# A change to a kernel

A Trainium2 kernel in Tile. Each change is traced through the code before it is run; then its result is given, and at the end why.

## The inputs

From the reference program:

~~~python
D_MODEL = 1024
BATCH = 1
SEQ = 128
DEPTH = 2
DEC_BATCH = 1
DEC_SEQ = 512
PAST_LEN = 128
GRID_W = 64
N_AB = (DEPTH + 1) // 2
N_C = DEPTH // 2
MLA_HEADS = 8
QK_NOPE_DIM = 64
QK_ROPE_DIM = 32
V_HEAD_DIM = 64
Q_LORA_RANK = 384
KV_LORA_RANK = 256
ROPE_BASE = 10000.0
ROPE_AXIS_DIM = QK_ROPE_DIM // 2
Q_BLOCK = 128
ATTN_SCALE = (QK_NOPE_DIM + QK_ROPE_DIM) ** -0.5
GMLP_GROUPS = 8
GMLP_CHUNK = 128
GMLP_WIDTH = D_MODEL // 2
GMLP_GROUP_DIM = GMLP_WIDTH // GMLP_GROUPS
QA_END = Q_LORA_RANK
KVA_END = QA_END + KV_LORA_RANK
KPE_END = KVA_END + QK_ROPE_DIM
IN_AB = KPE_END + 2 * GMLP_WIDTH
MIX_AB = MLA_HEADS * V_HEAD_DIM + GMLP_WIDTH
POOL_WINDOWS = (2, 4, 8, 16)
POOL_GROUP_DIM = D_MODEL // len(POOL_WINDOWS)
D_FF = 4 * D_MODEL
N_MOD = 6
EPS = 1e-6
kernel_name = 'hybrid_mla_gmlp_pool_diffusion_step'
_first_inputs = setup_inputs
_narrow_inputs = setup_inputs
~~~

The reference program's inputs, by name, type and shape:

~~~text
x_prompt: float32 [1, 128, 1024]
x_sample: float32 [1, 512, 1024]
cache_ckv: float32 [1, 1, 128, 256]
cache_kpe: float32 [1, 1, 128, 32]
c: float32 [1, 1024]
c_ctx: float32 [1024]
w_mod: float32 [2, 1024, 6144]
b_mod: float32 [2, 6144]
norm1_g: float32 [2, 1024]
norm2_g: float32 [2, 1024]
w_in_ab: float32 [1, 1024, 1696]
q_a_g: float32 [1, 384]
kv_a_g: float32 [1, 256]
w_q_b: float32 [1, 384, 768]
w_kv_b: float32 [1, 256, 1024]
gmlp_v_g: float32 [1, 512]
w_spatial: float32 [1, 8, 128, 128]
b_spatial: float32 [1, 8, 128]
w_out_ab: float32 [1, 1024, 1024]
w_pool: float32 [1, 4, 256, 256]
pool_scale: float32 [1, 1024]
w_ff1: float32 [2, 1024, 4096]
w_ff2: float32 [2, 4096, 1024]
final_g: float32 [1024]
~~~

## The kernel

This version passes the check below. Parts that the changes do not touch are left out, as marked.

~~~python
from contextlib import ExitStack
import numpy as np
import concourse.bass as bass
import concourse.tile as tile
from concourse import mybir
from concourse._compat import with_exitstack
from concourse.masks import make_identity
F32 = mybir.dt.float32
F32R = mybir.dt.float32r
AF = mybir.ActivationFunctionType
ALU = mybir.AluOpType
AX = mybir.AxisListType
PSUM = bass.MemoryType.PSUM
DRAM = bass.MemoryType.DRAM
D = 1024
KD = D // 128
NS, NP = 512, 128
T = NS + NP
NT = T // 128
NH = 8
NOPE, ROPE, VD = 64, 32, 64
RQ, RKV = 384, 256
GW = 512
FF = 4096
FB = 4
NFB = FF // (128 * FB)
PAST = 128
NKEY = PAST + T
EPS = 1e-6
SCALE = float((NOPE + ROPE) ** -0.5)
# ... lines 31 to 40 stand in the diff
KV_LAG = 1
KV_AT = {0: 0, 2: 3, 5: 6}
def segs(c):
    out = []
    if c[0] < NS:
        out.append((c[0], min(c[1], NS), 0))
    if c[1] > NS:
        out.append((max(c[0], NS), c[1], 1))
    return out
def run_gen(g):
    for _ in g:
        pass
class Background:
    def __init__(self):
        self.q = []
    def add(self, g):
        self.q.append(g)
    def step(self, n=1):
        while n > 0 and self.q:
            try:
                if next(self.q[0]) == "stop":
                    return
                n -= 1
            except StopIteration:
                self.q.pop(0)
    def drain(self):
        while self.q:
            self.step(1 << 30)
class Weights:
    def __init__(self, nc, raw):
        self.nc, self.raw = nc, raw
        self.items, self.loaded, self.done = [], 0, 0
        self.raw_live, self.raw_cap, self.tiles, self.live, self.cap = 0, RAWB, {}, 0, 0
        self.raws = {}
        self.slots = None
        self.caps = {}
        self.lo = nc.vector
        self.own = {}
# ... lines 79 to 81 left out
    def add(self, key, loads, size, use=None):
        self.items.append((key, loads, size, use))
    def loads(self):
        while self.loaded < len(self.items):
            key, loads, size, use = self.items[self.loaded]
            self.raw_cap = self.caps.get(key, self.raw_cap)
            if self.raw_live + len(loads) > self.raw_cap:
                return
            ts = []
            for src, shape in loads:
                t = self.raw.tile([128, 1024], F32, tag="raw", name="raw")
                n = int(np.prod(shape))
                v = t[:, 0:n]
                if len(shape) == 2:
                    v = v.rearrange("p (k n) -> p k n", k=shape[0])
                self.nc.sync.dma_start(out=v, in_=src)
                ts.append(t)
            self.raw_live += len(loads)
            self.raws[self.loaded] = ts
            self.loaded += 1
    def pump(self, n=1):
        if self.skip:
            self.skip = False
            return
        while n > 0 and self.done < len(self.items):
            key, loads, size, use = self.items[self.done]
            own = self.own.get(key)
            if use is None and own is None and self.live >= self.cap or key == self.hold:
                return
            self.loads()
            if self.done not in self.raws:
                return
            ts = self.raws.pop(self.done)
            if use is None:
                if own is None:
                    w = self.slots.tile([128, 2, 1024], F32R, tag="w", name="w")
                    self.live += 1
                else:
                    w = own()
                r = ts[0][:, 0:size]
                self.nc.scalar.activation(out=w[:, 0, 0:size], in_=r, func=AF.Copy)
                lo = self.nc.gpsimd if key[0] in self.slow else self.lo
                lo.tensor_tensor(
                    out=w[:, 1, 0:size], in0=r, in1=w[:, 0, 0:size].bitcast(F32), op=ALU.subtract
                )
                self.tiles[key] = w
                rest = None
            else:
                rest = use(ts)
            self.done += 1
            for f in self.later:
                f[0] -= 1
            self.flush(0)
            if rest:
                self.skip = False
                d = self.done
                self.pump()
                rest()
                self.skip = self.done > d
            self.used(len(loads))
            n -= 1
    def used(self, n):
        self.raw_live -= n
        self.loads()
    def flush(self, n=1 << 30):
        due = [f for f in self.later if f[0] <= n]
        self.later = [f for f in self.later if f[0] > n]
        for f in due:
            f[1]()
    def need(self, key):
        while key not in self.tiles:
            self.skip = False
            d = self.done
            self.pump(1)
            assert self.done > d, (key, self.items[self.done][0], self.live)
        return self.tiles[key]
    def free(self, key):
        del self.tiles[key]
        self.live -= key not in self.own
@with_exitstack
def body(ctx, tc, a):
    nc = tc.nc
    mm = nc.tensor.matmul
    act = nc.scalar.activation
    vec = nc.vector
    enter = ctx.enter_context
    enter(tc.manual_schedule())
    def pool(name, bufs, side=None, space=None):
# ... lines 170 to 172 left out
        if space is not None:
            kw["space"] = space
        s = ExitStack()
        p = s.enter_context(tc.tile_pool(name=name, bufs=bufs, **kw))
# ... lines 177 to 180 left out
    rawp, s_raw = pool("rawp", RAWB)
    sc, s_sc = pool("sc", 5)
    dr, s_dr = pool("dr", 1, space=DRAM)
    psa, s_psa = pool("psa", 1, space=PSUM)
    st = Weights(nc, rawp)
    bg = Background()
    def hl(hi, lo, src):
        act(out=hi, in_=src, func=AF.Copy)
        vec.tensor_tensor(out=lo, in0=src, in1=hi.bitcast(F32), op=ALU.subtract)
# ... lines 190 to 196 left out
    ones = const.tile([128, 1], F32, name="ones")
# ... lines 198 to 211 left out
    vec.tensor_scalar(out=sl, in0=sl, scalar1=1.0, scalar2=None, op0=ALU.add)
# ... lines 213 to 215 left out
    vec.tensor_tensor(out=cs[:, :, 0:2], in0=cvec, in1=sl, op=ALU.mult)
    modc = {}
# ... lines 218 to 235 left out
    def mod_end(l, g):
        ps = mod_ps.pop((l, g))
        row = sc.tile([128, 512], F32, tag="modrow", name="modrow", bufs=1)
# ... lines 239 to 254 left out
        modc[l, j] = m
# ... lines 256 to 273 left out
    mod0_row = sc.tile([128, 512], F32, tag="modrow", name="mod0_row", bufs=1)
# ... lines 275 to 281 left out
        ps = mod0_ps[:, half]
# ... lines 283 to 294 left out
    def mod0_cols(f, p):
        row = rows0.pop(f)
# ... lines 297 to 316 left out
    def vmod_use(l, j, k):
        def use(ts):
            if k == 0:
                mod_ps[l, j] = [rawp.tile([128, 1024], F32, tag="raw", name=f"acc{c}") for c in range(2)]
            acc, raw = mod_ps[l, j], ts[0]
# ... lines 322 to 334 left out
    def vmod_sum(l, j):
        acc = mod_ps.pop((l, j))
        ps = psa.tile([128, 512], F32, tag="mod", name="mod_ps")
# ... lines 338 to 342 left out
        row = sc.tile([128, 512], F32, tag="modrow", name="modrow", bufs=1)
        vec.tensor_copy(row, ps)
        mod_ps[l, j] = row
    def vmod_end(l, j):
        row = mod_ps.pop((l, j))
        pt = psa.tile([128, 4, 4, 32], F32, tag="mod", name="vmod_pt")
        for i in range(4):
            nc.tensor.transpose(pt[:, i, :, :].rearrange("p q n -> p (q n)"), row[:, tok(i)], ident)
        m = const.tile([128, 8, 2], F32, name=f"mod{l}{j}")
        for h in range(2):
            b = V["b_mod", l][:, 8 * j + 4 * h:8 * j + 4 * h + 4]
            vec.tensor_tensor(
                out=m[:, 4 * h:4 * h + 4, :], in0=pt[:, :, 2 * h:2 * h + 2, 0],
                in1=b.unsqueeze(2).to_broadcast([128, 4, 2]), op=ALU.add,
            )
        mod_done(l, j, m)
    def vmods(l):
        for j in range(6):
            for k in range(KD):
                w = a["w_mod"][l, k * 128:(k + 1) * 128, j * 1024:(j + 1) * 1024]
                yield ("mod", l, j, k), [(w, (1024,))], 0, vmod_use(l, j, k)
            yield None
    def tok(t):
        return slice(t * 128, (t + 1) * 128)
# ... lines 367 to 388 left out
    st.hold = ("mod", 0, 1, 0)
# ... lines 390 to 393 left out
    def add_w1(l, b):
        k = 0
        while k < KD:
            n = 1 if (l, b) == (0, 0) and k < 4 else 2
            W1.add(("w1", l, b, k))
            st.add(("w1", l, b, k), [(rows(a["w_ff1"][l], k, n, b * 512, 512), (n, 512))], n * 512)
            k += n
    def add_w2(l, b):
        for k in range(FB):
            r = (b * FB + k) * 128
            st.add(("w2", l, b, k), [(a["w_ff2"][l, r:r + 128, :], (1024,))], 1024)
    for l in range(2):
        add_w1(l, 0)
        vm = vmods(1)
        for b in range(1, NFB + 1):
# ... lines 409 to 412 left out
            if l == 0:
                ws, st.items[n0:] = st.items[n0:], []
                for i, w in enumerate(ws):
                    st.items.append(w)
                    v = next(vm, None) if VM_AT[0] <= 8 * b + i < VM_AT[1] else None
                    if v:
                        st.items.append(v)
                        st.caps.setdefault(v[0], RAWB - 2)
    def new_x():
        hs = [xp.tile([128, 4, T], F32, tag="X", name=f"x{i}") for i in range(2)]
# ... lines 423 to 430 left out
    tq = right.tile([128, 2, T], F32, name="tq")
    junk = tq.rearrange("p a t -> p (a t)")[:, 0:1024]
    xr = right.tile([128, KD, T], F32, tag="vn", name="xr")
# ... lines 434 to 443 left out
    st.loads()
    def rsqrt_cols(ss, n, dim, nm, scale=1.0):
        y, t, v = (sc.tile([128, 8], F32, tag="m", name=nm + i, bufs=10)[:, 0:n] for i in "ytv")
        vec.tensor_scalar(out=v, in0=ss, scalar1=1.0 / dim, scalar2=EPS, op0=ALU.mult, op1=ALU.add)
        act(out=y, in_=v, func=AF.Sqrt)
        vec.reciprocal(y, y)
        vec.tensor_tensor(out=t, in0=y, in1=v, op=ALU.mult)
        vec.scalar_tensor_tensor(out=t, in0=t, scalar=-0.5, in1=y, op0=ALU.mult, op1=ALU.mult)
        vec.scalar_tensor_tensor(out=y, in0=t, scalar=1.5, in1=y, op0=ALU.add, op1=ALU.mult)
        if scale != 1.0:
            vec.tensor_scalar(out=y, in0=y, scalar1=scale, scalar2=None, op0=ALU.mult)
        return y
    def subtiles(c):
        n = c[1] - c[0]
        out = [(o, 0) for o in range(0, n - 127, 128)]
        if n % 128:
            out.append((n - 128, 128 - n % 128))
        return out
    def spread(R, y, c):
        for j, (o, skip) in enumerate(subtiles(c)):
            mm(
# ... lines 465 to 467 left out
    class Norm:
        n_made = 0
        def __init__(self, x, c, eng=None):
            self.x, self.c, self.n = x, c, c[1] - c[0]
            self.eng = eng or nc.gpsimd
            self.wait, self.pairs = [], None
            Norm.n_made += 1
            self.seen, self.last = 0, []
            self.nm = f"nrm{Norm.n_made}"
            self.psum = lambda: psa.tile([128, 512], F32, tag="a", name="R_ps")
        def new(self, nm):
            return sc.tile([128, 332], F32, tag="n", name=nm)[:, 0:self.n]
        def square(self, k):
            if self.pairs is None:
                q = self.new("sq")
            else:
                if self.seen % 2 == 0:
                    self.pairs.append(new_hc("sq").bitcast(F32))
                q = self.pairs[-1][:, self.seen % 2, 0:self.n]
            act(out=q, in_=self.x[k][:, self.c[0]:self.c[1]], func=AF.Square)
            self.add()
# ... lines 489 to 495 stand in the diff
            else:
                self.last.append(q)
        def add(self):
            for q in self.wait:
                self.eng.tensor_tensor(out=self.acc, in0=self.acc, in1=q, op=ALU.add)
            self.wait = []
# ... lines 502 to 512 stand in the diff
            spread(self.R, y, self.c)
            yield
    def new_hc(nm):
        return hp.tile([128, 2, HW], F32R, tag="h", name=nm)
    def new_h(nm):
        return hp.tile([128, T], F32R, tag="h", name=nm)
    def norm_h(N, s, sh, H):
        x, c = N.x, N.c
        yield from N.rest()
        ts = []
        for k in range(KD + 1):
            if k < KD:
                t = N.new("ht")
                ts.append(t)
                H.append(new_hc(f"h{k}"))
                for c0, c1, m in segs(c):
                    v = slice(c0 - c[0], c1 - c[0])
                    vec.scalar_tensor_tensor(
                        out=t[:, v], in0=x[k][:, c0:c1], scalar=s[:, k, m:m + 1], in1=N.R[:, v],
                        op0=ALU.mult, op1=ALU.mult,
                    )
                    act(out=H[k][:, 0, v], in_=t[:, v], func=AF.Identity, bias=sh[:, k, m:m + 1])
            if k:
                for c0, c1, m in segs(c):
                    v = slice(c0 - c[0], c1 - c[0])
                    vec.scalar_tensor_tensor(
                        out=H[k - 1][:, 1, v], in0=ts[k - 1][:, v], scalar=sh[:, k - 1, m:m + 1],
                        in1=H[k - 1][:, 0, v].bitcast(F32), op0=ALU.add, op1=ALU.subtract,
                    )
                yield
    wk, s_wk = pool("wk0", 4, side="right")
    st.slow = SLOW
    st.slots, st.cap = wk, 4
    for k in range(2):
        st.own["wkv", k] = lambda k=k: wkv_t[k]
    C0 = ((0, 332), (332, T))
# ... lines 549 to 551 left out
    vec.tensor_scalar(out=b1, in0=V["b_mod", 0][:, 8:16], scalar1=1.0, scalar2=None, op0=ALU.add)
# ... lines 553 to 556 left out
    spread(misc[:, 0:NP], rx[:, 4:], (NS, T))
    H = [(new_h(f"hh{k}"), new_h(f"hl{k}")) for k in range(KD)]
    s, sh = modc[0, 1, "s"], modc[0, 0]
    def first_h(k):
        for c0, c1, m, R in ((0, NS, 0, Rx), (NS, T, 1, misc[:, 0:NP])):
            hi, lo = (t[:, c0:c1] for t in H[k])
            xv, b = xr[:, k, c0:c1], sh[:, k, m:m + 1]
            vec.scalar_tensor_tensor(
                out=xv, in0=x[k][:, c0:c1], scalar=s[:, k, m:m + 1], in1=R, op0=ALU.mult, op1=ALU.mult
# ... lines 566 to 570 left out
    def low(k, m):
        c0, c1 = (0, NS) if m == 0 else (NS, T)
        vec.scalar_tensor_tensor(
            out=H[k][1][:, c0:c1], in0=xr[:, k, c0:c1], scalar=sh[:, k, m:m + 1],
            in1=H[k][0][:, c0:c1].bitcast(F32), op0=ALU.add, op1=ALU.subtract,
        )
    def mm3(ps, st_, mv, first, last):
        mm(ps, lhsT=st_[0], rhs=mv[0], start=first, stop=False)
        mm(ps, lhsT=st_[0], rhs=mv[1], start=False, stop=False)
        mm(ps, lhsT=st_[1], rhs=mv[0], start=False, stop=last)
    def z_block(nm, items, n, pre=None):
        ps = [psp.tile([128, 512], F32, tag="z", name=f"{nm}_ps") for _ in range(NT)]
        for k0, nk in items:
            w = st.need((nm, k0))
            for k in range(k0, k0 + nk):
# ... lines 586 to 588 left out
                for t in range(NT):
                    mm3(
                        ps[t][:, 0:n],
                        (H[k][0][:, tok(t)], H[k][1][:, tok(t)]),
# ... lines 593 to 596 left out
                    if t == 2:
                        bg.step(2)
            st.free((nm, k0))
            if k0 != items[-1][0]:
                st.pump(2)
# ... lines 602 to 605 left out
    ps_kv = [psp.tile([128, 512], F32, tag="z", name="kv_ps") for _ in range(NT)]
    def kv_step(k):
# ... lines 608 to 611 left out
        for t in range(NT):
            mm3(
                ps_kv[t][:, 0:n],
                (H[k][0][:, tok(t)], H[k][1][:, tok(t)]),
# ... lines 616 to 619 left out
        if k == k0 + kv_k[k0] - 1:
            st.free(("kv", k0))
    st.pump(2)
    for f in range(KD + KV_LAG):
        if f < KD:
            if f < KD - 1:
                while f + 1 not in rows0:
                    st.pump()
# ... lines 628 to 631 left out
        if f + 1 in KV_AT:
            st.pump()
# ... lines 634 to 637 left out
    st.pump(2)
    kvt = right.tile([128, 6, RKV + 128], F32, tag="vn", name="kvt")
    nc.sync.dma_start(out=kvt[:, 0, 0:RKV], in_=a["cache_ckv"])
    xs = dr.tile([128, KD, T], F32, name="xs")
# ... lines 642 to 654 left out
    def kv_post():
        nc.sync.dma_start(out=a["new_kpe"], in_=kpe[:, NT, :])
        rot = sc.tile([128, 332], F32, tag="n", name="rot")[:, 0:256].rearrange("p (a t f) -> p a t f", a=2, t=4)
        vec.tensor_tensor(out=rot[:, 0], in0=kpe[:, 1:5, :], in1=kcs[:, 0], op=ALU.mult)
# ... lines 659 to 663 left out
        vec.tensor_tensor(out=kpe[:, 1:5, :], in0=rot[:, 0], in1=rot[:, 1], op=ALU.add)
# ... lines 665 to 711 left out
    bg.drain()
# ... lines 713 to 752 left out
    bg.drain()
# ... lines 754 to 759 left out
            junk = sc.tile([128, 512], F32, tag="modrow", name="junk5", bufs=1)
# ... lines 761 to 773 left out
    Q, last = [], []
    def late(*now):
        for lo, t, hi in last:
# ... lines 777 to 802 left out
    bg.drain()
# ... lines 804 to 814 left out
        vec.scalar_tensor_tensor(out=u, in0=p, scalar=V["b_s"][:, g:g + 1], in1=u, op0=ALU.add, op1=ALU.mult)
# ... lines 816 to 830 left out
    for hp_ in range(NH // 2):
        for c0 in (0, 384):
# ... lines 833 to 842 left out
            for e in range(2):
                r = slice(64 * e, 64 * e + 64)
                hi, lo = (t[r, 2 * hp_ + e, c0:c0 + 384] for t in kT)
# ... lines 846 to 865 left out
    at, s_at = pool("at", 1, side="right")
# ... lines 867 to 869 left out
    PTp = rawp.tile([128, 2, 128], F32, tag="raw", name="PTp")
    O, G = {}, {}
    cell = {}
# ... lines 873 to 879 left out
        ps = ps_s.tile([128, 2, 512], F32, tag="s", name="s_ps")
# ... lines 881 to 898 left out
        cell[i] = ps
# ... lines 900 to 903 left out
        ps = cell[i]
# ... lines 905 to 911 left out
        cell[i] = (v, m)
# ... lines 913 to 929 left out
        cell[i] = (P, m)
# ... lines 931 to 955 left out
    def transposes(i):
        kind, h, t = steps[i]
        todo = []
        if kind == "s":
            P = cell.pop(i)[0]
            part = PT[h % 2].rearrange("p t j n -> p (t j n)")
            for j in range(5):
# ... lines 963 to 966 left out
                if b % 4 == 3:
                    v = slice((b - 3) * 128, (b + 1) * 128)
                    todo.append((part[:, v], cell["pt"]))
            return todo
        pt = t_bank()
        if kind == "p":
            P = cell.pop(i)[0]
            for e in range(2):
                nc.tensor.transpose(pt[:, tok(e)], P[:, tok(e)], ident)
            todo.append((PTp, pt[:, 0:256].rearrange("p (j n) -> p j n", j=2)))
        else:
            G[h] = [new_hc(f"g{h}{ci}") for ci in range(2)]
# ... lines 979 to 983 left out
            for src, c0, c1 in ((pt, 0, 384), (p2, 384, T)):
                for ci, c in enumerate(C0):
                    a0, a1 = max(c0, c[0]), min(c1, c[1])
                    if a0 < a1:
                        hi, lo = (G[h][ci][:, i_, a0 - c[0]:a1 - c[0]] for i_ in range(2))
                        late.append((hi, lo, src[:, a0 - c0:a1 - c0]))
            cell["late"] = late
        return todo
    events = {}
    def pair(ps, n, j, p_, first, last):
        for e in range(2):
            rhs = PT[e][:, :, j, :] if n == NS else PTp[:, e, :]
            mm(
                ps[64 * e:64 * e + 64, 0:n], lhsT=vv[:, j, 2 * p_ + e, :], rhs=rhs,
                start=first, stop=last, tile_position=(0, 64 * e),
            )
    def heads_out(p_, ps, t0, n):
        o = out_tiles(p_)
        los = []
        for ci, c in enumerate(C0):
            a0, a1 = max(t0, c[0]), min(t0 + n, c[1])
            if a0 < a1:
                src = ps[:, a0 - t0:a1 - t0]
                hi, lo = (o[ci][:, j, a0 - c[0]:a1 - c[0]] for j in range(2))
                act(out=hi, in_=src, func=AF.Copy)
                los.append((hi, lo, src))
        return lows_of(los)
    def values(i, now):
        kind, h, t = steps[i]
        if kind == "s" and h % 2 and t == 3:
            ps = psa.tile([128, 512], F32, tag="a", name="o_ps")
            cell["o"] = ps
            for j in range(SPLIT):
                pair(ps, NS, j, h // 2, j == 0, False)
        elif kind == "p":
            ps = cell.pop("o")
            for j in range(SPLIT, 5):
                pair(ps, NS, j, h, False, j == 4)
            events.setdefault(now, []).append(lambda: heads_out(h, ps, 0, NS))
        elif kind == "g":
            ps = psa.tile([128, 512], F32, tag="mod" if h == NH // 2 - 1 else "a", name="op_ps")
            pair(ps, NP, 5, h, True, True)
            events.setdefault(now, []).append(lambda: heads_out(h, ps, NS, NP))
    def lows_of(todo):
        def f():
            for hi, lo, src in todo:
                vec.tensor_tensor(out=lo, in0=src, in1=hi.bitcast(F32), op=ALU.subtract)
        return f
    n_st = len(steps)
    st.raw_cap = RAWB - 1
    st.hold = "wo", 0
    LAG, turn = 3, [0]
    def copy(out, src):
        turn[0] += 1
        (vec.tensor_copy if turn[0] % 2 else nc.scalar.copy)(out, src)
    for i in range(n_st + LAG + 2):
# ... lines 1040 to 1042 left out
        if i % 3 != 2:
            st.pump()
# ... lines 1045 to 1052 left out
        for hi, lo, src in cell.pop("late", ()):
            act(out=hi, in_=src, func=AF.Copy)
            vec.tensor_tensor(out=lo, in0=src, in1=hi.bitcast(F32), op=ALU.subtract)
        for f in events.pop(i, ()) if i < n_st + LAG else ():
            f()()
        for n, (out, src) in enumerate(todo):
            copy(out, src)
# ... lines 1060 to 1069 left out
    st.slots, st.cap, st.hold, st.raw_cap = fw, 8, None, RAWB
    for k in range(4):
        st.own["w1", 0, 0, k] = lambda: fa.tile([128, 2, 512], F32R, tag="aa", name="w1h")
    for i in sorted(events):
        st.pump(2)
# ... lines 1075 to 1079 left out
    def residual(ps, d, c, gate, col=None):
        for c0, c1, m in segs(c):
            xv = x[d][:, c0:c1]
            p0 = col(c0) if col else c0 - c[0]
            vec.scalar_tensor_tensor(
                out=xv, in0=ps[:, p0:p0 + c1 - c0], scalar=gate[:, d, m:m + 1], in1=xv, op0=ALU.mult, op1=ALU.add
            )
    def bank(nm, n):
        return psm.tile([128, 512], F32, tag="m", name=nm)[:, 0:n]
    OG = [O[k] if k < 4 else G[k - 4] for k in range(8)]
    H = [[], []]
    for ci, c in enumerate(C0):
        n = c[1] - c[0]
        N = Norm(x, c)
        for d0, nd in ((0, 6), (6, 2)) if ci == 0 else ((d, 1) for d in range(KD)):
            pss = [bank("wo_ps", n) for _ in range(nd)]
            for j, k in enumerate(wo_k):
                w = st.need(("wo", k))
                for d in range(d0, d0 + nd):
                    mm3(
                        pss[d - d0],
                        (w[:, 0, tok(d)], w[:, 1, tok(d)]),
                        (OG[k][ci][:, 0, 0:n], OG[k][ci][:, 1, 0:n]),
                        j == 0,
                        j == 7,
                    )
                if d0 == KD - 1:
                    st.free(("wo", k))
                if ci and j % 4 == 1:
                    bg.step(3)
            for d in range(d0, d0 + nd):
                residual(pss[d - d0], d, c, modc[0, 2])
                N.square(d)
            if ci and d0 >= 3:
# ... lines 1114 to 1140 stand in the diff
            aa = A[b, f]
            r = fr.tile([128, 2, 352], F32, tag="r", name="r").rearrange("p a n -> p (a n)")
            for ci, ps in pss:
                c = C[ci]
                rv = r[:, c[0]:c[1]]
                act(out=rv, in_=ps, func=AF.Relu)
                vec.tensor_tensor(out=rv, in0=rv, in1=ps, op=ALU.mult)
            lo, hi = C[pss[0][0]][0], C[pss[-1][0]][1]
            act(out=aa[:, 0, lo:hi], in_=r[:, lo:hi], func=AF.Copy)
            vec.tensor_tensor(
                out=aa[:, 1, lo:hi], in0=r[:, lo:hi], in1=aa[:, 0, lo:hi].bitcast(F32), op=ALU.subtract
            )
        def down(b, d, c, ps=None, last=True):
            first = ps is None
            if first:
                ps = bank("dn_ps", c[1] - c[0])
            for k in range(FB):
                w = st.need(("w2", l, b, k))
                mm3(
                    ps,
                    (w[:, 0, tok(d)], w[:, 1, tok(d)]),
                    (A[b, k][:, 0, c[0]:c[1]], A[b, k][:, 1, c[0]:c[1]]),
                    first and k == 0,
                    last and k == FB - 1,
                )
            return ps
        def free1(b):
# ... lines 1168 to 1185 stand in the diff
        f2 = 0
        while f2 < NFB:
            if f1 < NFB and f1 < f2 + 2:
# ... lines 1189 to 1217 stand in the diff
                    st.pump()
                    for c in C:
                        residual(down(f2, d, c), d, c, modc[l, 5])
            else:
                for c in CL:
                    for d in range(KD):
                        st.pump()
                        residual(down(f2, d, c), d, c, modc[l, 5])
                        per_d(c, d)
                    per_c(c)
            for k in range(FB):
                st.free(("w2", l, f2, k))
            f2 += 1
    C1 = ((0, 324), (324, T))
    hg = {}
    PDs = {}
    cnt = const.tile([128, 4, 4, 8], F32, name="cnt")
    nc.gpsimd.dma_start(out=cnt, in_=a["cnt"])
# ... lines 1236 to 1241 stand in the diff
        return c0 - (C0[0][1] - HALO) + (0 if c0 < NS else PAD)
    def pool_h(ci):
        N = norms[C0[ci]]
        c, s, sh = N.c, modc[1, 1, "s"], modc[1, 0]
        yield from N.rest()
        for g in G_ORDER:
            for k in (2 * g, 2 * g + 1):
                t = N.new("pt")
                vec.tensor_tensor(out=t, in0=x[k][:, c[0]:c[1]], in1=N.R, op=ALU.mult)
                for c0, c1, m in segs(c):
                    v = slice(c0 - c[0], c1 - c[0])
                    p0 = pcol(ci, c0)
                    act(
                        out=hg[ci, g][:, k % 2, p0:p0 + c1 - c0], in_=t[:, v], func=AF.Identity,
# ... lines 1256 to 1268 stand in the diff
        j0 = pcol(ci, c[0]) - W // 2
        L = pcol(ci, c[1] - 1) + W // 2 - j0
        cur, w, i = hg[ci, g][:, :, j0:j0 + L], 1, 0
        if eng is nc.gpsimd:
            if ci:
                own = [rawp.tile([128, 1024], F32, tag="raw", name=f"win{j}") for j in range(2)]
                own = [t[:, 0:2 * HW].rearrange("p (k n) -> p k n", k=2) for t in own]
            else:
                own = [new_hc(f"win{j}").bitcast(F32) for j in range(2)]
        while w < W:
            L -= w
            if eng is nc.gpsimd:
                nxt = own[i % 2][:, :, 0:L]
            else:
                nxt = fr.tile([128, 2, 352], F32, tag="r", name="win")[:, :, 0:L]
            eng.tensor_tensor(out=nxt, in0=cur[:, :, 0:L], in1=cur[:, :, w:w + L], op=ALU.add)
            cur, w, i = nxt, 2 * w, i + 1
            yield
        cell["win", g] = cur
    def pool_diff(ci, g):
        c = C1[ci]
        W = 2 << g
        src = cell.pop(("win", g)) if g else None
        p0 = pcol(ci, c[0])
        L = pcol(ci, c[1] - 1) + 1 - p0
        hv = hg[ci, g][:, :, p0:p0 + L]
        dif = new_hc(f"dif{g}").bitcast(F32)[:, :, 0:L]
        PDs[ci, g] = dif
        ends = [at_ for at_ in (0, NS) if c[0] <= at_ < c[1]]
        if g == 0:
            prev = hg[ci, g][:, :, p0 - 1:p0 - 1 + L]
            vec.tensor_tensor(out=dif, in0=prev, in1=hv, op=ALU.subtract)
            for at_ in ends:
                v = pcol(ci, at_) - p0
                nc.gpsimd.memset(dif[:, :, v:v + 1], 0.0)
            yield
            return
        vec.scalar_tensor_tensor(out=dif, in0=src, scalar=1.0 / W, in1=hv, op0=ALU.mult, op1=ALU.subtract)
        for e, n, at_ in ((0, 1, 0), (1, 2, NS - PAD), (3, 1, T - PAD)):
            if c[0] <= at_ < c[1]:
                v0 = pcol(ci, at_) - p0
                d_, s_, h_ = (
                    t[:, :, v0:v0 + 2 * PAD * n].rearrange("p k (e m) -> p k e m", e=n)[:, :, :, 0:PAD]
                    for t in (dif, src, hv)
                ) if n > 1 else (t[:, :, v0:v0 + PAD].unsqueeze(2) for t in (dif, src, hv))
                cb = cnt[:, g, e:e + n, :].unsqueeze(1).to_broadcast([128, 2, n, PAD])
                vec.tensor_tensor(out=d_, in0=s_, in1=cb, op=ALU.mult)
                vec.tensor_tensor(out=d_, in0=d_, in1=h_, op=ALU.subtract)
        yield
    def pool_vec(ci):
        hgen = pool_h(ci)
        for _ in range(5):
            yield next(hgen)
        run_gen(windows(ci, 3, nc.gpsimd))
        yield from hgen
        for g in G_ORDER[1:]:
            if g:
                yield from windows(ci, g, vec)
            yield from pool_diff(ci, g)
        yield from pool_diff(ci, 3)
    def final_tile(t, fg):
        y = rawp.tile([128, D], F32, tag="raw", name="y")
        ss = sc.tile([128, 8], F32, tag="m", name="ssy", bufs=10)
        ps = []
        for q in range(2):
            p = bank("y_ps", 512)
            ps.append(p)
# ... lines 1336 to 1338 left out
        yield
        vec.tensor_tensor(out=ss[:, 2:3], in0=ss[:, 0:1], in1=ss[:, 1:2], op=ALU.add)
        r = rsqrt_cols(ss[:, 2:3], 1, D, f"ry{t}")
        yield
        for q in range(2):
            v = slice(512 * q, 512 * q + 512)
            vec.scalar_tensor_tensor(out=y[:, v], in0=ps[q], scalar=r, in1=fg[:, v], op0=ALU.mult, op1=ALU.mult)
        nc.sync.dma_start(out=a["y"][tok(t), :], in_=y)
        yield
    def final(c):
        if c[0] == 0:
            fg = rawp.tile([128, D], F32, tag="raw", name="fg")
            nc.sync.dma_start(out=fg, in_=a["final_g"].to_broadcast([128, D]))
            cell["fg"] = fg
        for t in range(c[0] // 128, c[1] // 128):
            bg.add(final_tile(t, cell["fg"]))
        if c[1] == T:
            bg.drain()
    def pool_mm(ci, N):
        c = C1[ci]
        p0 = pcol(ci, c[0])
        L = pcol(ci, c[1] - 1) + 1 - p0
        for g in G_ORDER[1:] + G_ORDER[:1]:
            for m in range(2):
                ps = bank("pool_ps", L)
                for k in range(2):
                    mm(
                        ps, lhsT=wp[g][:, k, tok(m)], rhs=PDs[ci, g][:, k, :],
                        start=(k == 0), stop=(k == 1),
# ... lines 1368 to 1373 stand in the diff
        src = a["w_pool"].rearrange("g (k p) n -> p g k n", p=128)
        for g in G_ORDER[1:] + G_ORDER[:1]:
# ... lines 1376 to 1384 stand in the diff
            if c == C0[1]:
                norms[c].pairs = []
# ... lines 1387 to 1396 stand in the diff
            for g in G_ORDER:
                hg[0, g] = new_hc(f"hg{g}").bitcast(F32)
# ... lines 1399 to 1439 stand in the diff
    return np.ascontiguousarray(v.reshape(-1, 128).T)
def _tables():
    f = np.float32
    t = np.arange(NS)
    inv = (f(10000.0) ** (-np.arange(0, 16, 2, dtype=f) / f(16))).astype(f)
    ang = np.stack([(t // 64).astype(f)[:, None] * inv, (t % 64).astype(f)[:, None] * inv], axis=1)
    cos, sin = np.cos(ang).astype(f), np.sin(ang).astype(f)
    c = np.stack([cos, cos], axis=2).reshape(NS, ROPE)
    s = np.stack([-sin, sin], axis=2).reshape(NS, ROPE)
    kcs = np.stack([c, s]).reshape(2, NS // 128, 128, ROPE).transpose(2, 0, 1, 3)
    tq = np.ones((128, 2, T), f)
    for par, (pe, sw) in enumerate(((64, 96), (0, 32))):
        tq[pe:pe + 32, par, 0:NS] = c.T
        tq[sw:sw + 32, par, 0:NS] = s.T
        tq[sw:sw + 32, par, NS:T] = 0.0
    cnt = np.zeros((4, 4, 8), f)
    for g, w in enumerate((2, 4, 8, 16)):
        for e, n in ((0, NS), (2, NP)):
            tt = np.arange(n)
            k = np.clip(tt + w // 2, 0, n) - np.clip(tt - w // 2, 0, n)
            cnt[g, e] = f(1) / k[:8].astype(f)
            cnt[g, e + 1] = f(1) / k[-8:].astype(f)
    cnt = np.broadcast_to(cnt, (128, 4, 4, 8))
    return np.ascontiguousarray(kcs), tq, np.ascontiguousarray(cnt)
def kernel(**inputs):
    import concourse.bacc as _bacc
    from concourse.bass_utils import run_bass_kernel_spmd as _run
    i = {k: np.asarray(v) for k, v in inputs.items()}
    kcs, tq, cnt = _tables()
    w_q = i["w_q_b"][0].reshape(RQ, NH, NOPE + ROPE)
    nope, pe = w_q[..., :NOPE], w_q[..., NOPE:]
    sw = pe.reshape(RQ, NH, 2, 2, 8)[:, :, :, ::-1].reshape(RQ, NH, ROPE)
    even = np.concatenate([nope, pe, sw], axis=-1)
    odd = np.concatenate([pe, sw, nope], axis=-1)
    w_qx = np.stack([even[:, 0::2], odd[:, 1::2]], axis=2).reshape(RQ, NH * 128)
    w_kv = i["w_kv_b"][0].reshape(RKV, NH, 2, 64).transpose(0, 2, 1, 3).reshape(RKV, 1024)
    vecs = []
    for l in range(2):
        vecs += [_cols(i["b_mod"][l]), _cols(i["norm1_g"][l]), _cols(i["norm2_g"][l])]
    vecs += [_cols(i["pool_scale"][0]), _cols(i["q_a_g"][0]), i["b_spatial"][0].T]
    arrays = {
# ... lines 1481 to 1500 left out
        "cnt": cnt,
    }
    outs = {"y": (T, D), "new_ckv": (NP, RKV), "new_kpe": (NP, ROPE)}
# ... lines 1504 to 1520 left out
~~~

## The check

Each version is built for the chip and then run in the instruction-level simulator with its race detector on. The run must end, and the outputs must be finite and agree with the reference within bounds. A version can fail by a data race, a semaphore race, a deadlock, NaN or inf, wrong values, a read of memory that it has not written, or a refusal by the build. The simulator fills memory that was never written with NaN and refuses most reads of bytes that still belong to an earlier tile. Tile gives a tile its slot at its first write; tiles of one tag take their slots in the order in which the code first writes them, while other ready work may be reordered; a deadlock over slots is found when the kernel is built. The race detector takes semaphore waits and drains, with what follows from them, as order. Queue order serves between TensorE's matmuls and transposes, except in the row-tile case below; on another engine it does not order a compute instruction's write after an earlier compute instruction's read, whatever the distance. It also counts as data races, when nothing orders them, two engines on one PSUM bank and 32-partition quadrant, reads included; two matmuls from different row tiles of one tiling mode into one bank and quadrant; and two Pool instructions in which different Q7 cores both read or both write the same 16 partitions, the cores being counted from each operand's start partition. A wait on an engine's compute instruction covers its earlier compute instructions. Most reads of SBUF or PSUM bytes last written under another tensor's name are refused, padding included.

## Change 1, to the kernel above

~~~diff
--- before.py
+++ after.py
@@ -31,10 +31,14 @@
 PAD = 8
 HW = 340
 RAWB = 5
-POOL_AT = 5
+POOL_AT = 6
 MID_AT = 5
+WIDE = 4
+NLAST = 2
+STEPS = (4,) * 8
+TURNS = '11', '', '1', '0w11', '0w11', '0110w', '011w', '011', '01', '1', '1', '1', '1', '111', '111', '', ''
 VM_LAG = 3, 4
-AHEAD = 4
+AHEAD = (4, 4), (1, 1, 1, 1, 1, 1, 2)
 SPLIT = 3
 SLOW = "ws", "wkv"
 VM_AT = 11, 64
@@ -489,7 +493,7 @@
             self.seen += 1
             if self.seen == 1:
                 self.acc = q
-            elif self.seen < KD - 1:
+            elif self.seen <= KD - NLAST:
                 self.wait.append(q)
                 if self.eng is nc.gpsimd:
                     self.add()
@@ -502,11 +506,12 @@
         def rest(self):
             sub = subtiles(self.c)
             yield "stop"
+            self.add()
             ps = self.psum()
             cols = ps[:, 400:400 + len(sub)]
             for j, (o, _) in enumerate(sub):
                 for i, q in enumerate([self.acc] + self.last):
-                    mm(cols[:, j:j + 1], lhsT=q[:, o:o + 128], rhs=ones, start=(i == 0), stop=(i == 2))
+                    mm(cols[:, j:j + 1], lhsT=q[:, o:o + 128], rhs=ones, start=(i == 0), stop=(i == len(self.last)))
             y = rsqrt_cols(cols, len(sub), D, self.nm)
             self.R = ps[:, 0:self.n]
             yield "stop"
@@ -1114,27 +1119,25 @@
                 st.pump()
         bg.add(norm_h(N, modc[0, 4, "s"], modc[0, 3], H[ci]))
         bg.step()
-    def mlp(l, C, H, lead, CL, per_d, per_c, mid, tick=None):
+    def mlp(l, C, H, lead, CL, per_d, per_c, mid, tick=None, turn=None):
         A = {}
-        def up(b, f, ci, tick=None):
+        def up(b, fs, ci, tick=None):
             n = C[ci][1] - C[ci][0]
-            ps = bank("up_ps", n)
+            pss = [bank("up_ps", n) for _ in fs]
             for k in range(KD):
-                if k == 4 and tick:
-                    tick()
-                key = ("w1", l, b, k)
-                o = f * 128
+                if tick:
+                    tick(k)
+                key, o = ("w1", l, b, k), 0
                 if key not in W1:
-                    key, o = ("w1", l, b, k - 1), o + 512
+                    key, o = ("w1", l, b, k - 1), 512
                 w = st.need(key)
-                mm3(
-                    ps,
-                    (w[:, 0, o:o + 128], w[:, 1, o:o + 128]),
-                    (H[ci][k][:, 0, 0:n], H[ci][k][:, 1, 0:n]),
-                    k == 0,
-                    k == KD - 1,
-                )
-            return ps
+                for f, ps in zip(fs, pss):
+                    v = slice(o + f * 128, o + f * 128 + 128)
+                    mm3(
+                        ps, (w[:, 0, v], w[:, 1, v]), (H[ci][k][:, 0, 0:n], H[ci][k][:, 1, 0:n]),
+                        k == 0, k == KD - 1,
+                    )
+            return pss
         def square_relu(b, f, pss):
             if (b, f) not in A:
                 A[b, f] = fa.tile([128, 2, T], F32R, tag="aa", name="aa")
@@ -1168,18 +1171,32 @@
             for k in range(KD):
                 if ("w1", l, b, k) in W1:
                     st.free(("w1", l, b, k))
+        def lead_tick(ci, k):
+            if turn and ci == 0:
+                turn(TURNS[k + 1])
+            else:
+                bg.step(STEPS[k])
         while not H[0]:
             bg.step()
         for ci in range(2):
-            for i in range(lead):
-                ps = up(i // FB, i % FB, ci, lambda: bg.step(3))
-                bg.step(4)
-                square_relu(i // FB, i % FB, [(ci, ps)])
-                if mid and not ci:
-                    mid(i)
-                if ci and i % FB == FB - 1:
-                    free1(i // FB)
-                st.pump()
+            i = 0
+            while i < lead:
+                n = WIDE if i == 0 else 1
+                b, fs = i // FB, [(i + j) % FB for j in range(n)]
+                pss = up(b, fs, ci, (lambda k: lead_tick(ci, k)) if n > 1 else lambda k: bg.step(3 * (k == 4 and not (turn and ci == 0))))
+                for j in range(n):
+                    if turn and ci == 0:
+                        turn(TURNS[9 + i + j])
+                    else:
+                        bg.step(4)
+                    square_relu(b, fs[j], [(ci, pss[j])])
+                    if mid and not ci:
+                        mid(i + j)
+                    if not (turn and n > 1 and ci == 0):
+                        st.pump()
+                i += n
+                if ci and i % FB == 0:
+                    free1(b)
             if ci == 0:
                 bg.drain()
         f1 = lead // FB
@@ -1189,29 +1206,32 @@
                 for f in range(FB):
                     pss = []
                     for ci in range(2):
-                        pss.append((ci, up(f1, f, ci)))
+                        pss.append((ci, up(f1, [f], ci)[0]))
                         st.pump()
                     square_relu(f1, f, pss)
                 free1(f1)
                 f1 += 1
                 continue
             if tick and f2 == NFB - 2:
-                for c in C:
-                    n = AHEAD if c is C[0] else 1
-                    for d0 in range(0, KD, n):
+                for c, sizes in zip(C, AHEAD):
+                    d0 = 0
+                    for n in sizes:
                         pss = []
                         for d in range(d0, d0 + n):
                             pss.append(down(f2, d, c, None, False))
-                            if n > 1:
+                            if c is C[0]:
                                 st.pump()
-                        tick(c)
+                        if c is C[1] and d0 + n == KD:
+                            for k in range(FB):
+                                st.free(("w2", l, f2, k))
+                        tick(c, d0)
                         for d in range(d0, d0 + n):
                             residual(down(f2 + 1, d, c, pss[d - d0]), d, c, modc[l, 5])
                             per_d(c, d)
+                        d0 += n
                     per_c(c)
-                for b in (f2, f2 + 1):
-                    for k in range(FB):
-                        st.free(("w2", l, b, k))
+                for k in range(FB):
+                    st.free(("w2", l, f2 + 1, k))
                 return
             if f2 < NFB - 1:
                 for d in range(KD):
@@ -1236,6 +1256,10 @@
     norms = {}
     G_ORDER = (3, 2, 1, 0)
     HALO = 16
+    H1 = [[], []]
+    def later_h(i):
+        yield from norm_h(N[i], modc[1, 4, "s"], modc[1, 3], H1[i])
+    g0 = later_h(0)
     def pcol(ci, c0):
         if ci == 0:
             return c0 + PAD
@@ -1256,13 +1280,18 @@
                         scale=s[:, k, m:m + 1], bias=sh[:, k, m:m + 1],
                     )
                 yield
+    def keep():
+        n = C0[0][1]
+        row = sc.tile([128, 512], F32, tag="modrow", name="halo", bufs=1)
+        cell["halo"] = row[:, 0:8 * HALO].rearrange("p (g k n) -> p g k n", g=4, k=2)
+        for g in G_ORDER:
+            nc.gpsimd.tensor_copy(cell["halo"][:, g], hg[0, g][:, :, pcol(0, n - HALO):pcol(0, n)])
     def next_h():
-        n = C0[0][1]
         for g in G_ORDER:
             hg[1, g] = fa.tile([128, 2, 352], F32, tag="aa", name=f"hh{g}")
             for z0 in (pcol(1, NS - 1) + 1, pcol(1, T - 1) + 1):
                 nc.gpsimd.memset(hg[1, g][:, :, z0:z0 + PAD], 0.0)
-            nc.gpsimd.tensor_copy(hg[1, g][:, :, 0:HALO], hg[0, g][:, :, pcol(0, n - HALO):pcol(0, n)])
+            nc.gpsimd.tensor_copy(hg[1, g][:, :, 0:HALO], cell["halo"][:, g])
     def windows(ci, g, eng):
         c = C1[ci]
         W = 2 << g
@@ -1368,6 +1397,8 @@
                     )
                 residual(ps, 2 * g + m, c, modc[1, 2, "p"], lambda c0: pcol(ci, c0) - p0)
                 N.square(2 * g + m)
+                if ci == 0 and m:
+                    st.pump()
     N = {}
     wp = {}
     def load_wp():
@@ -1376,9 +1407,21 @@
             wp[g] = new_hc(f"wp{g}").bitcast(F32).rearrange("p a n -> p (a n)")[:, 0:512]
             wp[g] = wp[g].rearrange("p (k n) -> p k n", k=2)
             nc.sync.dma_start(out=wp[g], in_=src[:, g])
-    def tick0(c):
-        if c == C0[1]:
+    def tick0(c, d):
+        if c == C0[0]:
+            return
+        if d != POOL_AT:
             bg.step(3)
+            return
+        bg.drain()
+        st.flush()
+        keep()
+        st.lo = nc.gpsimd
+        st.caps["w1", 1, 0, 0] = RAWB
+        N[0] = Norm(x, C1[0], vec)
+        pool_mm(0, N[0])
+        bg.add(g0)
+        bg.step()
     def per_d0(c, d):
         if d == 0:
             norms[c] = Norm(x, c)
@@ -1387,10 +1430,8 @@
         norms[c].square(d)
         if c == C0[1]:
             bg.step(3)
-            if d == POOL_AT:
-                bg.drain()
-                N[0] = Norm(x, C1[0], vec)
-                pool_mm(0, N[0])
+            if d >= POOL_AT:
+                st.pump()
     def per_c0(c):
         if c == C0[0]:
             load_wp()
@@ -1399,41 +1440,30 @@
                 nc.gpsimd.memset(hg[0, g][:, :, 0:PAD], 0.0)
             bg.add(pool_vec(0))
     mlp(0, C0, H, FB, C0, per_d0, per_c0, None, tick0)
-    H = [[], []]
+    H = H1
     N[1] = Norm(x, C1[1], vec)
     norms[C0[1]].psum = lambda: bank("R_ps", 512)
-    g0, g1 = norm_h(N[0], modc[1, 4, "s"], modc[1, 3], H[0]), pool_vec(1)
-    def go(g, n=1):
-        for _ in range(n):
-            next(g)
-    st.flush()
+    next_h()
+    g1 = pool_vec(1)
     st.raw_cap = RAWB
     st.caps["w1", 1, 1, 2] = RAWB - 2
-    go(g0, 2)
-    next_h()
-    st.pump(2)
-    go(g0, 3)
-    go(g1, 2)
-    go(g0)
-    st.pump(2)
-    go(g0)
-    go(g1)
-    st.lo = nc.gpsimd
-    for _ in range(4):
-        go(g0)
-        st.pump()
-    st.lo = vec
-    run_gen(g0)
-    bg.add(g1)
+    def turn1(what):
+        for t in what:
+            if t in "01":
+                next((g0, g1)[int(t)], None)
+            else:
+                st.lo = nc.gpsimd if t == "w" else vec
+                st.pump()
+                st.lo = vec
+    turn1(TURNS[0])
     def mid1(i):
-        if i == 3:
-            bg.drain()
+        if i == MID_AT:
+            turn1("1" * 30)
             st.raw_cap = RAWB
             st.loads()
-        if i == MID_AT:
             pool_mm(1, N[1])
             bg.add(norm_h(N[1], modc[1, 4, "s"], modc[1, 3], H[1]))
-    mlp(1, C1, H, 2 * FB, ((0, 384), (384, T)), lambda c, d: bg.step(2), lambda c: final(c), mid1)
+    mlp(1, C1, H, 2 * FB, ((0, 384), (384, T)), lambda c, d: bg.step(2), lambda c: final(c), mid1, None, turn1)
     for s_ in (s_psm, s_fw, s_fa, s_fr, s_psa, s_dr, s_sc, s_raw, s_xp, s_hp, s_const):
         s_.close()
 def _cols(v):
~~~

### Trace

1. Hunks in order.
- Constants: `POOL_AT` 6, `WIDE`, `NLAST`, `STEPS`, `TURNS`, and `AHEAD` as two tuples.
- `Norm.square`: the split of partial squares. `Norm.rest`: a new `self.add()` and stop index.
- `mlp`: `up` takes several `f` and several "m" banks. `lead_tick` and the `turn` callback are new. Pumps in the lead loop change.
- Last two down blocks: block sizes from `AHEAD`, w2(f2) freed before the last tick, `tick(c, d0)`.
- `H1`, `later_h`, `g0` made early. `keep` copies the halo into tag "modrow" and `next_h` reads it back.
- `pool_mm`: a pump per `g` when `ci == 0`.
- `tick0` now runs `keep`, `pool_mm(0)` and the start of `g0`. `per_d0` pumps at d 6 and 7.
- Tail: `next_h` after mlp 0, `raw_cap`, `caps`, `turn1`, `mid1`.

2. Norm. `self.seen <= KD - NLAST` is seen <= 6, and the old `seen < KD - 1` was also seen <= 6. `last` gets squares 7 and 8, so `len(self.last)` is 2, the old stop index. With `vec`, square 6 sits in `wait` until the next `square` calls `self.add()`. The added call in `rest` then finds an empty list. Nothing changes in the sums.

3. Wide `up`. fs = [0,1,2,3] at i = 0. For key k even, o = 0, columns f*128 to f*128+127. For k odd, o = 512, the second row block of the [2, 512] load. That matches the old `o + 512`. Each bank gets its own `start` at k = 0, so four groups stand open in four separate banks. The old code already opened six `wo_ps` banks of tag "m" together. The bank count closes.

4. Generators. `g0 = later_h(0)` binds nothing until the first `next`. That comes at `bg.step()` in `tick0`, after `N[0] = Norm(x, C1[0], vec)` and after `st.flush()`. Are `modc[1,3]` and `modc[1,4]` present? The mod items lie at indices 11 to 63 of 8*b+i, hence before the w2(0,7) items, all of which are converted by the first C0[0] residual. The flush runs what remains. The names exist.

5. Halo. `keep` reads hg[0,g] columns pcol(0,316)=324 to 340, inside HW = 340, and writes 8*16 = 128 columns of "halo". The tag "modrow" has one buffer. Does any other modrow tile come between `keep` and `next_h`? The vmod rows were flushed before it and no mod item remains. The halo bytes survive. Pool in and out of SBUF is legal, and `next_h` reads under the same tile name.

6. x columns. `pool_mm(0)` updates 0 to 324, complete after C0[0]. The pending residuals for d 6 and 7 at that moment cover C0[1] = 332 to 640, so these ranges are disjoint. `norms[C0[0]]` has been consumed by the preceding `bg.drain()`.

7. Weight slots at the tick. Before it, live = 8: w2(0,6) and w2(0,7). The four frees bring live to 4. `pool_mm(0)` pumps four times (g = 2, 1, 0, 3 at m = 1). Each pump converts one of w1(1,0,0), (1,0,2), (1,0,4), (1,0,6). Live ends at 8, and the two pumps in `per_d0` return at once. The w slots balance.

8. Raw slots over the same stretch. `rawp` has RAWB = 5. The mod items carry `st.caps.setdefault(v[0], RAWB - 2)`, so raw_cap is 3 after them. When the last w2(0,7) item was converted, `used` called `loads`, leaving items A0, A1, A2 loaded (A0..A3 = w1(1,0,0/2/4/6)). Let A4..A7 = w1(1,1,0/2/4/6), then w2(1,0,*) as A8 onward. The printed add loop hides the order of w1(b) against w2(b-1). However, `mlp` with lead 8 needs both w1(1,0) and w1(1,1), eight slots, before any w2(1,0), so only this order can work.
During the four pumps: converting A0 loads A3, A1 loads A4, A2 loads A5, A3 loads A6. `st.caps["w1", 1, 0, 0] = RAWB` comes after A0 was loaded, so it has no effect. If it did have effect, loading would be further ahead. Either way A5 = ("w1",1,1,2) is loaded inside `tick0`.

9. Now the tail: `st.raw_cap = RAWB`, then `st.caps["w1", 1, 1, 2] = RAWB - 2`. `loads` consults `caps` only for `self.items[self.loaded]`, and `loaded` is already at A7. Is the lower cap ever taken? In the old code A5 was not loaded here: all eight w2 tiles stayed live through `pool_mm(0)`, so only A0 to A2 were loaded and the first pumps met the key. In the new code the key has been passed, and raw_cap stays 5.

10. Who needs the two reserved slots? `windows(1, 3, nc.gpsimd)` makes `own = [rawp.tile(... tag="raw" ...) for j in range(2)]`. `pool_vec(1)` reaches it at its sixth `next`: two "stop" yields and one more in `rest`, k = 6, k = 7, then `run_gen(windows(...))`.
Counting in `turn1`: TURNS[0] '11' gives 2. Tick k=0 gives none. k=1 '1' gives 3. k=2 '0w11': 0, a pump, then 4 and 5. k=3 '0w11': 0, a pump, then the sixth.

11. Raw tiles at that point. Live is 4 after w2(0,7) is freed, so both pumps run. Pump at k=2: `self.loads()` takes A7 and A8 (raw_live 5), converts A4, then loads A9. Pump at k=3: converts A5 and loads A10. The five slots now belong to A6, A7, A8, A9, A10, their DMAs written in the code before win0.
win0's first write is `eng.tensor_tensor(out=nxt, ...)` on Pool and needs A6's slot. A6 is read by a later pump, the 'w' of '0110w' at k=4, where `st.lo = nc.gpsimd`. Its subtract stands behind win0's write on the Pool queue. The Trainium skill, in its TensorE page's queue notes, has GPSIMD as strict FIFO per Q7. `manual_schedule()` is entered, so does any other printed line move that pump earlier? None does.
win0 waits for A6's release, and A6's last reader waits behind win0: a cycle. win1 would want A7's slot in the same way.

12. Remaining places. `mid1` restores `st.raw_cap = RAWB` at i = 5 after finishing g1, which shows the reservation was meant to hold while the windows lived. The halo copies, `turn1("1" * 30)` with a default in `next`, and `free1(b)` at i = 4 and 8 with b = 0 and 1 are consistent. The hp buffer count is hidden, so no sum is formed for tag "h".

13. Weighing. The numerics, the halo and the weight slots hold on the printed lines. The missed cap leaves zero raw slots for two Pool-written window tiles, and their release sits later on the same queue. That holds on every schedule, because it follows from code order, and slot deadlocks are found at the build. The remaining doubt is in hidden lines that might change raw_cap or the item order. The forecast is a deadlock over tag "raw", met when the kernel is built.

Verdict before the run: it deadlocks (chance of passing: 12 in 100).

### Result

The version deadlocked.

~~~text
DeadlockException: Deadlock detected!
Tile win0_8102 (needed by I-8104, InstTensorTensor from kernel.py::1313) is waiting for a slot of tag 'raw' of pool 'rawp' (bufs=5); all of that tag's slots are held by raw_7923, raw_8063, raw_8065, raw_8070, raw_8100.
If the tiles on a line above must be live at the same time, raise bufs= for their tag or give some of them another tag.
  line 1541, in kernel: with tile.TileContext(nc) as tc:
~~~

## Trying a fix

Steps 9 to 11 found it: `win0_8102`, wanted by I-8104, finds the five `raw` slots held by 7923, 8063, 8065, 8070 and 8100, which are A6 to A10. The tail must cap directly at `RAWB - 2`; the equally late cap in `tick0` goes too.

~~~diff
--- before.py
+++ after.py
@@ -1418,5 +1418,4 @@
         keep()
         st.lo = nc.gpsimd
-        st.caps["w1", 1, 0, 0] = RAWB
         N[0] = Norm(x, C1[0], vec)
         pool_mm(0, N[0])
@@ -1446,6 +1445,5 @@
     next_h()
     g1 = pool_vec(1)
-    st.raw_cap = RAWB
-    st.caps["w1", 1, 1, 2] = RAWB - 2
+    st.raw_cap = RAWB - 2
     def turn1(what):
         for t in what:
~~~

With three raw tiles live, the pump at k = 3 leaves A6, A7 and A8, so `win0` and `win1` get the two slots of A4 and A5, whose readers come earlier. `mid1` raises the cap only after `g1` has ended. The conversions keep their places. The risk is a second fault behind the first: the buffer counts of tags "h", "m" and "aa" are not printed, and the wide block is new. It likely passes. Chance of passing: 77 in 100.

The patched version passed the check.

The run confirms that two slots left to the windows end the deadlock; the patched version was not run on a chip. The patch cures the fault and gives up only loading ahead until `mid1`. The forecast's "the two slots of A4 and A5" is not certain: two slots are free, but which two is not printed. A6 to A10 rest on step 8's inferred item order. Removing the cap in `tick0` was not tested alone.

## Why change 1 failed

`loads` reads `caps` only for the item that it is about to load, so a cap set under a key already passed changes nothing. A tile whose tag has no free slot waits for a release, and under `manual_schedule()` a release that stands later on the waiting write's own queue closes a cycle if no other slot of the tag can come free. Before the change `pool_mm` had no pump and the w2 frees of the last two blocks came later, so the key was still ahead when the cap was set.

On a chip. The build stops while the instructions are being ordered, so no program exists and nothing reaches a chip.

The trace in hindsight. The forecast was right, by the real cause. Steps 8 to 11 decided it. Step 3 is too broad where it gives `o = 512` for every odd k: `add_w1` loads k = 0 to 3 of block (0, 0) one at a time, so k = 1 and 3 there have keys of their own and `o = 0`, in the old code as well. Nothing in the forecast turns on that. Step 8 inferred the item order behind left-out lines, and the message and the passing run fit that inference without printing it. The result settles step 13's doubt about hidden lines altering `raw_cap`. Step 12 formed no sum for tag "h"; the patched version, which leaves that tag's use as the change made it, passed.

To carry over. When a change moves prefetch pumps earlier, check that a cap keyed to a queue item is still set before that item is loaded, and count the live slots of the shared tag at the first write of each tile that relied on the cap.
